# A change to a kernel

A Trainium2 kernel in raw Bass. Each change is traced through the code before it is run; then its result is given, and at the end why.

## The inputs

From the reference program:

~~~python
D_MODEL = 1024
BATCH = 1
SEQ = 512
DEPTH = 2
N_EVEN = (DEPTH + 1) // 2
N_ODD = DEPTH // 2
HGRN_HEADS = 4
HGRN_DK = 128
HGRN_DV = 128
HGRN_QK_WIDTH = HGRN_HEADS * HGRN_DK
HGRN_V_WIDTH = HGRN_HEADS * HGRN_DV
HGRN_CHUNK = 32
S5_WIDTH = D_MODEL // 2
S5_GROUP = 16
S5_GROUPS = S5_WIDTH // S5_GROUP
S5_STATE = 64
EVEN_PROJ = 2 * HGRN_QK_WIDTH + 2 * HGRN_V_WIDTH + S5_WIDTH
EVEN_MIX = HGRN_V_WIDTH + S5_WIDTH
GDN_HEADS = 8
GDN_DK = 128
GDN_DV = 128
GDN_QK = GDN_HEADS * GDN_DK
GDN_V = GDN_HEADS * GDN_DV
GDN_CONV = 4
GDN_CHUNK = 64
ODD_PROJ = 2 * GDN_QK + 2 * GDN_V + 2 * GDN_HEADS
PEER_HEADS = 8
PEER_NKEYS = 128
PEER_EXPERTS = PEER_NKEYS * PEER_NKEYS
PEER_DKEY = 256
PEER_DHALF = PEER_DKEY // 2
PEER_TOPK = 16
PEER_BLOCK = 128
RMS_EPS = 1e-6
L2_EPS = 1e-6
kernel_name = 'hybrid_hgrn2_s5_gdn_peer'
~~~

The reference program's inputs, by name, type and shape:

~~~text
x: float32 [1, 512, 1024]
norm_mix_w: float32 [2, 1024]
norm_ffn_w: float32 [2, 1024]
norm_out_w: float32 [1024]
ev_in_w: float32 [1, 1024, 2560]
ev_out_w: float32 [1, 1024, 1024]
hgrn_lb: float32 [2, 512]
hgrn_gn_w: float32 [1, 128]
s5_a_re: float32 [1, 32, 64]
s5_a_im: float32 [1, 32, 64]
s5_log_dt: float32 [1, 32]
s5_b_re: float32 [1, 32, 64, 16]
s5_b_im: float32 [1, 32, 64, 16]
s5_c_re: float32 [1, 32, 16, 64]
s5_c_im: float32 [1, 32, 16, 64]
s5_d: float32 [1, 32, 16]
s5_glu_w: float32 [1, 512, 512]
od_in_w: float32 [1, 1024, 4112]
od_out_w: float32 [1, 1024, 1024]
gdn_conv_w: float32 [1, 4, 3072]
gdn_a_log: float32 [1, 8]
gdn_dt_bias: float32 [1, 8]
gdn_gn_w: float32 [1, 128]
peer_wq: float32 [2, 1024, 2048]
peer_sub_keys: float32 [2, 2, 128, 128]
peer_u: float32 [2, 16384, 1024]
peer_v: float32 [2, 16384, 1024]
~~~

## The kernel

This version passes the check below. Parts that the changes do not touch are left out, as marked.

~~~python
import math
from contextlib import ExitStack
import concourse.bass as bass
from concourse import mybir
F32 = mybir.dt.float32
I32 = mybir.dt.int32
U32 = mybir.dt.uint32
ALU = mybir.AluOpType
ACT = mybir.ActivationFunctionType
AX = mybir.AxisListType
P = 128
D = 1024
T = 512
DC = D // P
TT = T // P
HG = 4
HC = 32
NCH = T // HC
ST = 16
GH = 8
PH = 8
NK = 128
TOPK = 16
E = NK * NK
EPS = 1e-6
HGRN_SCALE = 128 ** -0.5
GDN_SCALE = 128 ** -0.5
TWO_PI_HI = 6.28125
TWO_PI_LO = 6.283185307179586 - 6.28125
ROUND = 12582912.0
LOWEST = -3.0e38
ROOT_SET = "natural_log_exp_and_others"
NS = 8
NS_LONG = 15
PAIRS = 4
HEADS = PH * TT
GT = 2 * P
ROUNDS = 2 * HEADS
ROUTE_SLOT = 9
NSLOT = 4
SMALL = [("norm_w", 5 * DC), ("s5_are", ST), ("s5_aim", ST), ("s5_ldt", ST), ("s5_d", 4),
         ("lb", 8), ("gn", 2), ("conv", 96), ("ab", 16), ("ba_w", DC * 16), ("keys", 4 * NK)]
SMALL_AT = {}
_at = 0
for _n, _w in SMALL:
    SMALL_AT[_n] = (_at, _w)
    _at += _w
NSMALL = _at
ARENA = 42888
class Chain:
    def __init__(self, eng, sem):
        self.eng, self.sem, self.base, self.k = eng, sem, 0, 0
    def link(self, ins):
# ... lines 54 to 60 stand in the diff
    r = (-2, 14, 30, 46)[gi] + q
    return 16 * r + (8 if r == 0 else 9 if r % 8 == 0 and r > 0 else 2)
QUERIES = sorted(((gi, q) for gi in range(4) for q in range(PH)), key=lambda x: query_at(*x))
QUERY_N = {x: n for n, x in enumerate(QUERIES)}
def kept_apart(gi, q):
    return gi in QUERY_AT and q >= 4
def head_in_at(g, hd):
    return 13 + 25 * hd if g else (-167, -152, -119, -107)[hd]
def head_at(g, hd):
    return head_in_at(1, hd) + 5 if g else (-139, -132, -112, -100)[hd]
def state_at(g, st):
    return 6 + 7 * st if g else 4 * st - 134
def proj_at(g, x):
    if x[0] != "u":
        return head_in_at(g, x[0]) + 3 * x[1]
    return 1 + 3 * x[1] if g else (-170, -155, -128, -123)[x[1]]
PROJ = [("u", i) for i in range(4)] + [(hd, j) for hd in range(HG) for j in range(4)]
PROJ_N = {(g, x): 20 * g + n for g in range(2) for n, x in enumerate(sorted(PROJ, key=lambda x: proj_at(g, x)))}
def mixed_at(g):
    return state_at(g, ST) + 2
# ... lines 81 to 89 stand in the diff
    return back_at(m, p - 1) + 7 if p else first_at(m) + 11 + 6 * m
# ... lines 91 to 97 stand in the diff
    return n if n <= 4 else n + 4
def front_step(p):
# ... lines 100 to 106 stand in the diff
_uses = {}
for _i in range(ROUNDS * TOPK):
    _held = _uses.setdefault(slot_of(_i), [])
    SLOT_BEFORE[_i] = _held[-1] if _held else None
    SLOT_USE[_i] = len(_held) + 1
    _held.append(_i)
def block_of(k):
    return 2 * (k // 8) + k % 2
def rows_at(t, i):
    return TOPK * PH * t + (-7, -5.5, -4, -2.5, 0.5, 2, 3.5, 5)[i]
def finish_at(t, i):
    late = {0: 28, 2: 7, 4: 12}.get(t, 0)
    return TOPK * (PH * t + 8) + (6, 7, 8.5)[i] + late
def out_step(gi):
    return (0, 2.5, 1.5, 1.5)[gi]
def out_slot(gi):
    return spread(("even", 0, 1)[gi - 1])
def g_slot(g):
    return spread("even") if g else None
def weight_order():
    todo = []
    for g in range(2):
        for x in PROJ:
            at = x[1] if x[0] == "u" else (8, 4, 12, 16)[x[1]] + x[0]
            todo.append((spread("even")(proj_at(g, x)) if g else proj_at(g, x), 1, "e_mm", PROJ_N[g, x], at))
    for gi in range(4):
        for q in range(PH):
            for c in range(2):
                todo.append((query_at(gi, q) + 1.5 * c, 0, "q_mm", QUERY_N[gi, q] * 2 + c,
                             (28, 84)[gi // 2] + 2 * q + c))
        if gi:
            for c in range(8):
                todo.append((out_slot(gi)(out_at(gi) + out_step(gi) * c), 1, "o_mm", 8 * (gi - 1) + c, (20, 76)[gi // 2] + c))
    for m in range(2):
        for p in range(4):
            for i in range(6):
                todo.append((spread(m)(front_at(m, p) + front_step(p) * i), 1, "m_mm", (4 * m + p) * 6 + i,
                             44 + 8 * (i // 2) + 2 * p + i % 2))
    todo.sort()
    return todo
WROUND = [int(x[0] // TOPK) for x in weight_order()]
WEIGHTS = [x[2:] for x in weight_order()]
WSLOT = {(x[0], x[1]): n for n, x in enumerate(WEIGHTS)}
def side_order():
    todo = [(-10, "q", 0, -1), (-9, "sc", 0, -1), (-8, "q", 0, -2), (-7, "sc", 0, -2), (4.5, "q", 0, 0), (6.7, "sc", 0, 0)]
    for gi in range(4):
        for q in range(PH):
            if gi or q > 1:
                todo += [(query_at(gi, q) + 1.5, "q", gi, q), (query_at(gi, q) + 4.5, "sc", gi, q)]
    for t in range(1, 2 * TT):
        todo += [(rows_at(t, i), "x", t, i) for i in range(8)]
    for t in range(2 * TT):
        todo += [(finish_at(t, i), "hy", t, i) for i in range(3)]
    todo.sort()
    return [x[1:] for x in todo]
SIDE = {x: n for n, x in enumerate(side_order())}
SIDE_MM = {}
_n = 0
for _x in SIDE:
    _n += _x[0] != "q"
    SIDE_MM[_x] = _n
def states_before(n):
    return 2 * min(n, 4) + max(n - 4, 0)
class Paced:
    def __init__(self, start, steps, slot=None):
        self.start, self.steps, self.slot = start, steps, slot or (lambda t: t)
        self.due = self.slot(start)
    def upto(self, now):
        while self.due <= now:
            step = next(self.steps, None)
            self.due = math.inf if step is None else self.slot(self.start + step)
def trunk(nc, xT, wall, glu_w, s5_b, s5_bt, s5_c, small, uv_tab, out):
    ctx = ExitStack()
    with ctx:
        def sb(name, shape, dt=F32):
            return ctx.enter_context(nc.sbuf_tensor(name, shape, dt))
        def sem(name):
            return ctx.enter_context(nc.semaphore(name))
        h = sb("h", [P, DC, T])
        wring = sb("wring", [P, NSLOT, DC, P])
# ... lines 187 to 292 left out
        def pair_row(at, part):
            n = slot_of(at)
            row = ring[:, n, :] if n < NS else ring_more[:, n - NS, :]
            return row[:, D * part:D * part + D]
# ... lines 297 to 300 left out
        raw = [region(28160 + 520 * i, 520) for i in range(3)]
# ... lines 302 to 326 left out
        def raw_in(i):
            return raw[i][:, 0:518].rearrange("p (e t) -> p e t", e=2)
# ... lines 329 to 438 left out
        def _(pool):
# ... lines 440 to 456 left out
            def gather(g, k):
# ... lines 458 to 462 left out
                if at == LONG_FROM:
# ... lines 464 to 480 left out
        def _(pe):
# ... lines 482 to 747 left out
                    if k % 4 == 0:
                        pe.wait_ge(s["hsq_ready"], 2 * t + k // 4 + 1)
                    mm = pe.matmul(ps[(3, 5)[t]][:, 0:P], mean_d[:, :], first_sq2[t][:, k, :], start=(k == 0),
                                   stop=(k == DC - 1))
                mm.then_inc(s["hsum"], 1)
            def first_query(hd):
                side_free(("q", 0, -1 - hd))
                pe.wait_ge(s["xn_first"], 1)
                for c in range(2):
                    n = WSLOT["q_mm", 2 * hd + c]
                    pe.wait_ge(w_arrived[n % NSLOT], 16 * (n // NSLOT + 1))
                    for k in range(DC):
                        mm = pe.matmul(side[:, GT * c:GT * c + P], wring[:, n % NSLOT, k, :], xn[:, k, tl(0)],
                                       start=(k == 0), stop=(k == DC - 1), skip_group_check=True)
                mm.then_inc(s["q_first"], 1)
            def first_scores(hd):
                side_free(("sc", 0, -1 - hd))
                for j in range(2):
                    mm = pe.matmul(side[:, tl(j)], pq[:, j, 0:P], keys[:, 0, j, :], start=(j == 0), stop=(j == 1),
                                   skip_group_check=True)
                mm.then_inc(s["side_mm"], 1)
            def two_heads():
                side_free(("q", 0, 0))
                pe.wait_ge(s["xn_ready"], 1)
                for hd in range(2):
                    for c in range(2):
                        if hd + c:
                            yield 0.5 * (2 * hd + c)
                        n, at = WSLOT["q_mm", 2 * hd + c], GT * c + P * hd
                        for k in range(DC):
                            mm = pe.matmul(side[:, at:at + P], wring[:, n % NSLOT, k, :], xn[:, k, tl(1)],
                                           start=(k == 0), stop=(k == DC - 1), skip_group_check=True)
                        mm.then_inc(s["q_mm"], 1)
                yield 3
                side_free(("sc", 0, 0))
                for j in range(4):
                    mm = pe.matmul(side[:, tl(j)], pq[:, j % 2, tl(j // 2)], keys[:, 0, j % 2, :], start=(j == 0),
                                   stop=(j == 3), skip_group_check=True)
                mm.then_inc(s["side_mm"], 1)
            def first_glu():
                def part(ks, n):
                    o = ps[(6, 5)[n // 2]][:, GT * (n % 2):GT * (n % 2) + GT]
                    for k in ks:
                        mm = pe.matmul(o, glu_w2[0][:, k, P * n:P * n + P], uT[:, k, :], start=(n % 2 + k == 0),
                                       stop=(k == 3), skip_group_check=True)
                    return mm
                pe.wait_ge(s["s5_gelu"], 1)
                pe.wait_ge(s["glu_loaded"], 16)
                pe.wait_ge(s["root_ready"], 2)
                for n in (0, 1):
                    part(range(3), n)
                yield 1.5
                pe.wait_ge(s["hg_root"], 4)
                for n in (2, 3):
                    part(range(3), n)
                yield 5
                pe.wait_ge(s["mixh_ready"], 4)
                first_rows(0, 0, range(DC))
                yield 11.5
                pe.wait_ge(s["s5_gelu"], 2)
                for n in range(4):
                    mm = part((3,), n)
                    if n % 2:
                        mm.then_inc(s["s5_glu"], 1)
            def glu(g):
                pe.wait_ge(s["s5_gelu"], 3)
                pe.wait_ge(s["glu_loaded"], 32)
                for n in range(4):
                    o = ps[2 + n // 2][:, GT * (n % 2):GT * (n % 2) + GT]
                    for k in range(4):
                        mm = pe.matmul(o, glu_w2[1][:, k, P * n:P * n + P], uT[:, k, :], start=(k == 0), stop=(k == 3),
                                       skip_group_check=True)
                    if n % 2:
                        mm.then_inc(s["s5_glu"], 1)
                        if n == 1:
                            yield 1
            def gates_in(m):
                yield 10.5
                pe.wait_ge(s["tile_normed"], m + 1)
                if m:
# ... lines 828 to 837 stand in the diff
                pe.matmul(ps[3][:, 16:32], ones[:, :], gcols, start=True, stop=True,
                          skip_group_check=True).then_inc(s["dec_mm"], 1)
            def front(m, p):
                n, step = 4 * m + p, front_step(p)
                for i in range(6):
                    yield step * i
                    if i == 0:
                        pe.wait_ge(s["tile_normed"], m + 1)
                        if n:
                            pe.wait_ge(s["vb_ready"], n)
                    if i == 2 and n:
                        pe.wait_ge(s["att_ready"], n)
                    if i in (0, 2) and n == 4:
                        pe.wait_ge(s["z_done"], 5 + i // 2)
                    if i == 4:
                        pe.wait_ge(s["l2_root"], 2 * n + 1)
                    o = ps[i // 2 % 2][:, GT * (i % 2):GT * (i % 2) + GT]
                    for half in range(2):
                        if half:
                            yield step * i + (1.5 if p else 1)
                        weights("m_mm", 6 * n + i, half, o, [hm[:, k, :] for k in range(DC)])
                    if i in (3, 5):
                        e = i // 2 - 1
                        yield step * (2 * e + 2) + 4.5
                        pe.wait_ge(s["l2_sq"], 2 * n + e + 1)
                        pe.matmul(ps[e][:, :], ones[:, :], raw[e][:, 0:T], start=True,
                                  stop=True).then_inc(s["l2_sum"], 1)
            def z_in(m):
                for c in range(DC):
                    o = ps[z_banks(m)[c // 2]][:, GT * (c % 2):GT * (c % 2) + GT]
                    yield z_at(m, c) - z_at(m, 0)
                    if m == 0:
                        pe.wait_ge(s["z_loaded"], (48, 96, 128)[c // 3])
                        if c == 0:
                            pe.wait_ge(s["vb_ready"], 4)
                        elif c == 2:
                            pe.wait_ge(s["att_ready"], 4)
                        elif c % 2 == 0:
                            pe.wait_ge(s["z_done"], c // 2 - 1)
                    elif c == 0:
                        pe.wait_ge(s["tile_normed"], 2)
                    elif c == 4:
                        pe.wait_ge(s["a_abs"], 2)
                    elif c == 6:
                        pe.wait_ge(s["scale_cols"], 2)
                    for k in range(DC):
                        if k == 4:
                            yield z_at(m, c) - z_at(m, 0) + 0.5
                        mm = pe.matmul(o, z_w[c][:, k, :], hm[:, k, :], start=(k == 0), stop=(k == DC - 1),
                                       skip_group_check=True)
                    mm.then_inc(s["z_mm"], 1)
            def back(m, p):
                n = 4 * m + p
                hd = [2 * p + j // 2 for j in range(4)]
                pe.wait_ge(s["raw_ready"], 3 * n + 3)
                pe.wait_ge(s["l2_root"], 2 * n + 2)
                if n == 4:
                    pe.wait_ge(s["z_done"], 8)
                pe.wait_ge(s["scale_cols"], m + 1)
                for j in range(4):
                    pe.matmul(ps[0][:, tl(j)], beta_c[:, j % 2, hd[j]:hd[j] + 1].to_broadcast([P, P]), ident[:, :],
                              start=(j == 0), stop=(j == 3), skip_group_check=True)
                for j in range(4):
                    mm = pe.matmul(ps[1][:, tl(j)], g_c[:, j % 2, hd[j]:hd[j] + 1].to_broadcast([P, P]), maskc[:, :],
                                   start=(j == 0), stop=False, skip_group_check=True)
                mm.then_inc(s["bc_mm"], 1)
                yield 1.5
                pe.wait_ge(s["gq_exp"], n + 1)
                pe.wait_ge(s["masks_built"], 2)
                for j in range(4):
                    mm = pe.matmul(ps[1][:, tl(j)], ident[:, :], lowm[:, :], start=False, stop=(j == 3),
                                   skip_group_check=True)
                mm.then_inc(s["msk_mm"], 1)
                yield 2
                pe.wait_ge(s["kb_ready"], n + 1)
                for j in range(4):
                    mm = pe.matmul(ps[0][:, tl(j)], conv[1][:, tl(j)], kbT[:, tl(j)], start=(j == 0), stop=(j == 3),
                                   skip_group_check=True)
                mm.then_inc(s["kk_mm"], 1)
                yield 3.5
# ... lines 918 to 1039 left out
            paced += [Paced(first_at(m), gates_in(m), spread(m)) for m in range(2)]
# ... lines 1041 to 1044 left out
            for x in range(-360, 0):
                for part in paced:
                    part.upto(x / 2)
# ... lines 1048 to 1070 left out
            for r in range(ROUNDS + 1):
                for x in range(2 * TOPK):
# ... lines 1073 to 1077 left out
                    now = TOPK * r + k
                    for c in range(2):
                        if now - 1.5 * c in queries:
                            query(*queries[now - 1.5 * c], c)
                    if now - 4.5 in queries:
                        scores(*queries[now - 4.5])
                    if now in rows:
                        to_rows(*rows[now])
                    if now in finishes:
                        finish(*finishes[now])
                    if k == 6.5 and r + 1 < ROUNDS:
                        across(r + 1)
                    for part in paced:
                        part.upto(TOPK * r + k)
        @block.scalar
        def _(act):
# ... lines 1094 to 1214 left out
                act.wait_ge(s["hg_f"], n + 1)
                act.wait_ge(s["lb_ready"], 1)
                act.activation(head_key(g, hd), head_kd(g, hd), ACT.Identity, scale=noml[:, hd:hd + 1],
                               bias=oml[:, hd:hd + 1])
                act.activation(head_cum(g, hd), head_kd(g, hd), ACT.Ln, scale=oml[:, hd:hd + 1],
                               bias=lbv[:, hd:hd + 1]).then_inc(s["hg_ln"], 1)
                yield 6.5
                act.wait_ge(s["e_mm"], PROJ_N[g, (hd, 1)] + 1)
                act.activation(head_q(g, hd), b1[:, lo], ACT.Silu).then_inc(s["hg_q"], 1)
                yield 9.5
                act.wait_ge(s["e_mm"], PROJ_N[g, (hd, 2)] + 1)
                act.activation(head_v(g, hd), b0[:, lo], ACT.Copy).then_inc(s["hg_v"], 1)
                yield 12.5
                act.wait_ge(s["e_mm"], PROJ_N[g, (hd, 3)] + 1)
                act.activation(head_gate(g, hd), b1[:, lo], ACT.Silu).then_inc(s["hg_g"], 1)
            def head(g, hd):
                n = 4 * g + hd
                b0, b1 = head_banks(g, hd)
                cum, kd = head_cum(g, hd), head_kd(g, hd)
                lo = slice(0, GT)
                yield 2
                act.wait_ge(s["hg_cum"], n + 1)
                act.activation(head_att(g, hd), cum, ACT.Exp)
                act.activation(head_ke(g, hd), cum, ACT.Exp, scale=-1.0).then_inc(s["hg_exp"], 1)
                act.activation(kd, kd, ACT.Exp)
                act.activation(totH[:, hd, :], cum.rearrange("p (c l) -> p c l", l=HC)[:, :, HC - 1],
                               ACT.Exp).then_inc(s["hg_exp"], 1)
                yield 9
                act.wait_ge(s["hg_tr"], n + 1)
                act.activation(head_buf(g, hd, 4, 2 * GT), b1[:, :], ACT.Copy).then_inc(s["hg_trc"], 1)
                yield 15
                act.wait_ge(s["hg_o"], n + 1)
                act.activation(cum, b0[:, lo], ACT.Square).then_inc(s["hg_sq"], 1)
                yield 17
                act.preload_act_table_set(ROOT_SET)
                act.wait_ge(s["hg_sum"], n + 1)
                root = head_ke(g, hd)
                own.link(act.activation(root, b1[:, lo], ACT.Ln, bias=eps_col))
                act.activation(root, root, ACT.Exp, scale=-0.5).then_inc(s["hg_root"], 1)
            def first_glu():
                act.wait_ge(s["s5_ysum"], 3)
                act.activation(uT[:, 0:3, :], uT[:, 0:3, :], ACT.Gelu).then_inc(s["s5_gelu"], 1)
                yield 12.5
                act.wait_ge(s["s5_ysum"], 4)
                act.activation(uT[:, 3, :], uT[:, 3, :], ACT.Gelu).then_inc(s["s5_gelu"], 1)
                for i in range(2):
                    yield 14 + i
                    act.wait_ge(s["s5_glu"], i + 1)
                    act.activation(sg[:, 2 * i:2 * i + 2, :], heads2(ps[(6, 5)[i]][:, :]),
                                   ACT.Sigmoid).then_inc(s["s5_sig"], 1)
            def first_norm(t):
                for i in range(2):
                    act.wait_ge(s["out_added"], 2 * t + i + 1)
                    act.activation(first_sq2[t][:, 4 * i:4 * i + 4, :], h[:, 4 * i:4 * i + 4, tl(t)],
                                   ACT.Square).then_inc(s["hsq_ready"], 1)
                act.preload_act_table_set(ROOT_SET)
                act.wait_ge(s["hsum"], t + 1)
                act.wait_ge(s["hm_ready"], 4)
                own.link(act.activation(nrt[:, tl(t)], ps[(3, 5)[t]][:, 0:P], ACT.Ln, bias=eps_col))
                act.activation(nrt[:, tl(t)], nrt[:, tl(t)], ACT.Exp, scale=-0.5).then_inc(s["h_root"], 1)
            def first_query(hd):
                act.wait_ge(s["q_first"], hd + 1)
                act.activation(pq[:, :, 0:P], side[:, :].rearrange("p (c t) -> p c t", c=2)[:, :, 0:P],
                               ACT.Copy).then_inc(s["side_done"], 1)
            def first_scores(hd):
                act.wait_ge(s["side_mm"], SIDE_MM["sc", 0, -1 - hd])
                act.activation(sc[:, hd, :], side[:, 0:GT], ACT.Copy).then_inc(s["side_done"], 1)
            def two_heads():
                act.wait_ge(s["q_mm"], 4)
                act.activation(pq, side[:, :].rearrange("p (c t) -> p c t", c=2), ACT.Copy).then_inc(s["side_done"], 1)
                yield 1.5
                act.wait_ge(s["side_mm"], SIDE_MM["sc", 0, 0])
                act.activation(sc[:, 2:4, :], side[:, :].rearrange("p (g k) -> p g k", g=2),
                               ACT.Copy).then_inc(s["side_done"], 1)
            def glu(g):
                act.wait_ge(s["s5_ysum"], 8)
                act.activation(uT, uT, ACT.Gelu).then_inc(s["s5_gelu"], 1)
                for i in range(2):
                    yield 2.5 + i
                    act.wait_ge(s["s5_glu"], 2 * g + i + 1)
# ... lines 1295 to 1315 stand in the diff
                n, step = 4 * m + p, front_step(p)
                for i in range(3):
                    yield step * (2 * i + 2)
                    act.wait_ge(s["m_mm"], 6 * n + 2 * i + 2)
                    if n:
                        act.wait_ge(s["l2_done"], 2 * n)
                        act.wait_ge(s["att_ready"], n)
                    else:
                        act.wait_ge(s["masks_built"], 2)
                    src = heads2(ps[i % 2][:, :])
                    mark(act.activation(raw_in(i)[:, :, 0:3], tails[:, i, 2 * p:2 * p + 2, :], ACT.Copy))
                    act.activation(raw_in(i)[:, :, 3:GT + 3], src, ACT.Copy)
                    if m == 0:
                        settled()
                        act.activation(tails[:, i, 2 * p:2 * p + 2, :], src[:, :, GT - 3:GT], ACT.Copy)
                    for e in range(2):
                        mm = act.activation(heads2(conv[i])[:, e, :], src[:, e, :], ACT.Copy,
                                            scale=conv_w[:, GH * i + 2 * p + e, 3:4])
                    mm.then_inc(s["raw_ready"], 1)
                    yield step * (2 * i + 2) + 3
                    act.wait_ge(s["conv_done"], 3 * n + i + 1)
                    if i == 2:
                        act.activation(conv[i], conv[i], ACT.Silu).then_inc(s["v_ready"], 1)
                        break
                    own.link(act.activation(conv[i], conv[i], ACT.Silu))
                    act.activation(raw[i][:, 0:T], conv[i], ACT.Square).then_inc(s["l2_sq"], 1)
                    yield step * (2 * i + 2) + 5
                    act.preload_act_table_set(ROOT_SET)
                    act.wait_ge(s["l2_sum"], 2 * n + i + 1)
                    own.link(act.activation(raw[i][:, 0:T], ps[i][:, :], ACT.Ln, bias=eps_col))
                    act.activation(raw[i][:, 0:T], raw[i][:, 0:T], ACT.Exp, scale=-0.5).then_inc(s["l2_root"], 1)
            def z_in(m):
                for i in range(4):
                    yield z_at(m, 2 * i + 1) - z_at(m, 0) + 1.5
                    act.wait_ge(s["z_mm"], 8 * m + 2 * i + 2)
                    if m:
                        act.wait_ge(s["o_mm"], 16)
                        dst = zT[:, 2 * i:2 * i + 2, :]
                    else:
                        if i >= 2:
                            act.wait_ge(s["mix1_ready"], 4 + i - 1)
                        dst = heads2(z_gate[i % 2])
                    act.activation(dst, heads2(ps[z_banks(m)[i]][:, :]), ACT.Silu).then_inc(s["z_done"], 1)
            def back(m, p):
                n = 4 * m + p
                hd = [2 * p + j // 2 for j in range(4)]
                for x in (inv, invT):
                    mm = act.activation(tiles4(x), ident[:, :].unsqueeze(1).to_broadcast([P, 4, P]), ACT.Copy)
                mm.then_inc(s["eye_ready"], 1)
                yield 1
                act.wait_ge(s["bc_mm"], n + 1)
                act.activation(qdT, ps[1][:, :], ACT.Exp).then_inc(s["gq_exp"], 1)
                yield 2
                act.wait_ge(s["msk_mm"], n + 1)
                act.wait_ge(s["tail_exp"], m + 1)
                for j in range(4):
                    mm = act.activation(lmT[:, tl(j)], ps[1][:, tl(j)], ACT.Relu, scale=-1.0,
                                        bias=dec_c[:, j % 2, hd[j]:hd[j] + 1])
                own.link(mm)
                act.activation(lmT, lmT, ACT.Exp, scale=-1.0).then_inc(s["lm_exp"], 1)
                yield 4
                act.wait_ge(s["ktr_mm"], n + 1)
                act.wait_ge(s["scale_cols"], m + 1)
                if n:
                    act.wait_ge(s["gs_ready"], states_before(n))
                for j in range(4):
                    act.activation(kbe[:, tl(j)], ps[1][:, tl(j)], ACT.Copy, scale=kbe_c[:, j % 2, hd[j]:hd[j] + 1])
                for j in range(4):
                    mm = act.activation(ktail[:, tl(j)], ps[1][:, tl(j)], ACT.Copy,
                                        scale=tail_c[:, j % 2, hd[j]:hd[j] + 1])
                mm.then_inc(s["kt_ready"], 1)
                yield 5
                act.wait_ge(s["vtr_mm"], n + 1)
                for j in range(4):
                    mm = act.activation(vb[:, tl(j)], ps[0][:, tl(j)], ACT.Copy,
                                        scale=beta_c[:, j % 2, hd[j]:hd[j] + 1])
                mm.then_inc(s["vb_ready"], 1)
                for l in range(1, 7):
                    yield 7.5 + 3 * (l - 1)
                    act.wait_ge(s["x_mm"], 7 * n + l + 1)
# ... lines 1396 to 1442 left out
            paced += [Paced(first_at(m), gates_in(m), spread(m)) for m in range(2)]
# ... lines 1444 to 1447 left out
            for x in range(-360, 0):
                for part in paced:
                    part.upto(x / 2)
# ... lines 1451 to 1466 left out
            for r in range(ROUNDS + 1):
                done = r // PH - 1 if r % PH == 0 and r else None
                for x in range(2 * TOPK):
# ... lines 1470 to 1478 left out
                    now = TOPK * r + k
                    if now - 3.5 in queries:
                        query(*queries[now - 3.5])
                    if now - 5 in queries:
                        scores(*queries[now - 5])
                    if now - 0.5 in rows:
                        to_rows(*rows[now - 0.5])
                    if now - 0.5 in finishes:
                        finish(*finishes[now - 0.5])
                    if r == 14 and k == 2:
                        decay_rate()
                    for part in paced:
                        part.upto(TOPK * r + k)
        @block.vector
        def _(dve):
# ... lines 1494 to 1818 left out
                mark(m)
                yield
                settled()
                for at, _, _, c in both:
                    m = tt(at, at, top_f[:, c, :].unsqueeze(1).to_broadcast([P, TOPK, TOPK]), ALU.mult)
                mark(m)
                yield
                settled()
                for at, _, dst, _ in both:
                    m = dve.tensor_reduce(dst, at, AX.X, ALU.add)
                mark(m)
                yield
                settled()
                mark(stt(exp_a, exp_a, float(NK), exp_b, ALU.mult, ALU.add))
                yield
                settled()
                tt(mine[:, 0:2], in_blocks(exp_a), in_block, ALU.mult)
                dve.wait_ge(s["soft_exp"], g + 1)
                mark(dve.reciprocal(soft_s, soft_s))
                settled()
                mark(ts(soft_e, soft_e, soft_s, None, ALU.mult))
                settled()
                tt(mine[:, 2:4], in_blocks(soft_e), in_block, ALU.mult).then_inc(s["ids_found"], 1)
            def across(g):
                dve.wait_ge(s["ids_mm"], g + 1)
                ts(ids[g % 2], ps[6][:, 0:TOPK], float(g // HEADS * E), None, ALU.add).then_inc(s["ids_ready"], 1)
                dve.tensor_copy(gate[g % 2], ps[6][:, TOPK:2 * TOPK]).then_inc(s["gate_found"], 1)
            def dot(g, k):
                at = g * TOPK + k
                if g == 0 and k % 8 < 2:
                    dve.wait_ge(s["rows_done"], 2 * block_of(k) + 4)
                elif g % PH == 0 and k % 8 < 2:
                    dve.wait_ge(s["side_done"], SIDE["x", g // PH, 2 * block_of(k) + 1] + 1)
                dve.wait_ge(arrived[slot_of(at)], 16 * SLOT_USE[at])
                u = pair_row(at, 0)
                dve.tensor_tensor_reduce(u, u, xrep[:, block_of(k), :], 1.0, 0.0, ALU.mult, ALU.add,
                                         dots[g % 2][:, k:k + 1]).then_inc(s["dot_done"], 1)
            def tile_done(t):
                yield 10
                dve.wait_ge(s["tile_root"], t + 1)
                if t < TT:
                    m, n, root, src, dst = t // 2, 2, trt, h[:, :, own_tokens(t // 2)], hm
                    if m:
                        dve.wait_ge(s["z_mm"], 8)
                else:
                    n, root, src, dst = 4, trt[:, tl(t % 2)], h[:, :, tl(t % TT)], ysq
                for i in range(4):
                    m = norm_apply(n, root, src, dst, (2 * i, 2 * i + 1))
                    if t == 2 * TT - 1 and i == 1:
                        m.then_inc(s["half_normed"], 1)
                    if i < 3:
                        yield 11 + i
                m.then_inc(s["tile_normed"], 1)
            def masks():
                at = [zT[:, i // 2, P * (i % 2):P * (i % 2) + P] for i in range(7)]
                row, col, xr, sh = (x.bitcast(U32) for x in at[0:4])
                up, dn, shf = at[4:7]
                dve.wait_ge(s["const_pool"], 3)
                tt(up, row, col, ALU.is_lt)
                mark(tt(xr, row, col, ALU.bitwise_xor))
                yield 1
                tt(dn, row, col, ALU.is_gt)
                dve.memset(tails, 0.0)
                mark(ts(lowm[:, :], maskc[:, :], -1.0, 1.0e30, ALU.add, ALU.mult))
                for l in range(7):
                    yield 2 + 3 * l
                    settled()
                    mark(ts(sh, xr, l, None, ALU.logical_shift_right))
                    yield 3 + 3 * l
                    settled()
                    mark(ts(shf, sh, 1, None, ALU.is_equal))
                    yield 4 + 3 * l
                    settled()
                    tt(maskl[:, 0, l, :], shf, dn, ALU.mult)
                    m = tt(maskl[:, 1, l, :], shf, up, ALU.mult)
                    if l < 6:
                        mark(m)
                m.then_inc(s["masks_built"], 1)
                yield 24
                dve.wait_ge(s["masks_built"], 2)
# ... lines 1899 to 1919 stand in the diff
            def front(m, p):
                n, step = 4 * m + p, front_step(p)
                for i in range(3):
                    for j in (2, 1, 0):
                        yield step * (2 * i + 2) + 2 - j / 2
                        if j == 2:
                            dve.wait_ge(s["raw_ready"], 3 * n + i + 1)
                        else:
                            settled()
                        for e in range(2):
                            o = heads2(conv[i])[:, e, :]
                            mm = stt(o, raw_in(i)[:, e, j:j + GT], conv_w[:, GH * i + 2 * p + e, j:j + 1], o, ALU.mult,
                                     ALU.add)
                        if j:
                            mark(mm)
                    mm.then_inc(s["conv_done"], 1)
                    if i < 2:
                        yield step * (2 * i + 2) + 6
                        dve.wait_ge(s["l2_root"], 2 * n + i + 1)
                        stt(conv[i], raw[i][:, 0:T], (GDN_SCALE, 1.0)[i], conv[i], ALU.mult,
                            ALU.mult).then_inc(s["l2_done"], 1)
            def update(dst, mask, src):
                return dve.copy_predicated(tiles4(dst), mask.bitcast(U32).unsqueeze(1).to_broadcast([P, 4, P]),
                                           tiles4(src))
            def back(m, p):
                n = 4 * m + p
                yield 1
                dve.wait_ge(s["bc_mm"], n + 1)
                dve.wait_ge(s["l2_done"], 2 * n + 2)
                tt(kbT, conv[1], ps[0][:, :], ALU.mult).then_inc(s["kb_ready"], 1)
                yield 2.5
                dve.wait_ge(s["gq_exp"], n + 1)
                tt(qdT, conv[0], qdT, ALU.mult).then_inc(s["qd_ready"], 1)
                yield 3
                dve.wait_ge(s["kk_mm"], n + 1)
                dve.wait_ge(s["lm_exp"], n + 1)
                stt(negA, ps[0][:, :], -1.0, lmT, ALU.mult, ALU.mult).then_inc(s["negA_ready"], 1)
                yield 5
                dve.wait_ge(s["x_mm"], 7 * n + 1)
                update(inv, maskl[:, 0, 0, :], ps[2][:, :])
                dve.wait_ge(s["negA_ready"], n + 1)
                update(invT, maskl[:, 1, 0, :], negA).then_inc(s["wt_done"], 1)
                yield 6.5
                dve.wait_ge(s["qk_mm"], n + 1)
                tt(lmT, ps[1][:, :], lmT, ALU.mult).then_inc(s["att_ready"], 1)
                for l in range(1, 5):
                    yield 9 + 3 * (l - 1)
                    dve.wait_ge(s["y_mm"], 6 * n + l)
                    update(inv, maskl[:, 0, l, :], ps[3][:, :])
                    update(invT, maskl[:, 1, l, :], ps[2][:, :]).then_inc(s["wt_done"], 1)
                for t in range(2 - m):
                    yield 30.5 if t else 27.5 + m
                    dve.wait_ge(s["gds_mm"], states_before(n) + t + 1)
                    for e in range(2):
                        x, ds = gstate[:, 2 * p + e, :], ps[2][:, tl(2 + e)]
                        if m or t:
                            dve.wait_ge(s["gs_ready"], states_before(n) if t == 0 else states_before(n) + 1)
                            mm = stt(x, x, tot_c[:, t, 2 * p + e:2 * p + e + 1], ds, ALU.mult, ALU.add)
                        else:
                            mm = dve.tensor_copy(x, ds)
                    mm.then_inc(s["gs_ready"], 1)
                yield 33 + m / 2
                dve.wait_ge(s["g_root"], n + 1)
                z = zT[:, 2 * p:2 * p + 2, :]
                if m:
                    mark(stt(xs, ps[3][:, :], gn_col[:, 1:2], xs, ALU.mult, ALU.mult))
                    settled()
                    dve.wait_ge(s["z_done"], n + 1)
                    tt(z, heads2(xs), z, ALU.mult).then_inc(s["mix1_ready"], 1)
                else:
                    stt(z, heads2(ps[3][:, :]), gn_col[:, 1:2], heads2(xs), ALU.mult,
                        ALU.mult).then_inc(s["mix1_ready"], 1)
            def z_in(m):
                for i in range(4):
                    yield max(z_at(0, 2 * i + 1) + 2, back_at(0, 3) + 33.5) - z_at(0, 0)
                    dve.wait_ge(s["z_done"], i + 1)
                    dve.wait_ge(s["mix1_ready"], 4 + i)
                    z = zT[:, 2 * i:2 * i + 2, :]
                    tt(z, z, heads2(z_gate[i % 2]), ALU.mult).then_inc(s["mix1_ready"], 1)
            def out_rows(gi):
# ... lines 2000 to 2019 left out
            paced += [Paced(first_at(m), gates_in(m), spread(m)) for m in range(2)]
# ... lines 2021 to 2024 left out
            for x in range(-360, 0):
                for part in paced:
                    part.upto(x / 2)
# ... lines 2028 to 2036 left out
            for r in range(ROUNDS + 1):
                for k in range(TOPK):
# ... lines 2039 to 2042 left out
                    for part in paced:
                        part.upto(TOPK * r + k)
# ... lines 2045 to 2054 left out
                    for part in paced:
                        part.upto(TOPK * r + k + 0.5)
# ... lines 2057 to 2114 left out
~~~

## The check

Each version is built for the chip and then run in the instruction-level simulator with its race detector on. The run must end, and the outputs must be finite and agree with the reference within bounds. A version can fail by a data race, a semaphore race, a deadlock, NaN or inf, wrong values, a read of memory that it has not written, or a refusal by the build. The simulator fills memory that was never written with NaN and refuses most reads of bytes that still belong to an earlier tile. The race detector takes semaphore waits and drains, with what follows from them, as order. Queue order serves between TensorE's matmuls and transposes, except in the row-tile case below; on another engine it does not order a compute instruction's write after an earlier compute instruction's read, whatever the distance. It also counts as data races, when nothing orders them, two engines on one PSUM bank and 32-partition quadrant, reads included; two matmuls from different row tiles of one tiling mode into one bank and quadrant; and two Pool instructions in which different Q7 cores both read or both write the same 16 partitions, the cores being counted from each operand's start partition. A wait on an engine's compute instruction covers its earlier compute instructions. Most reads of SBUF or PSUM bytes last written under another tensor's name are refused, padding included.

## Change 1, to the kernel above

~~~diff
--- before.py
+++ after.py
@@ -54,7 +54,7 @@
         self.k += 1
         ins.then_inc(self.sem, 1)
         self.eng.wait_ge(self.sem, self.base + self.k)
-QUERY_AT = {1: (226, 242, 265, 270, 201, 210, 219, 235), 2: (482, 498, 521, 526, 472, 477, 487, 492)}
+QUERY_AT = {1: (226, 242, 265, 270, 201, 210, 219, 235), 2: (482, 498, 517.5, 522.5, 477, 487, 492, 527.5)}
 def query_at(gi, q):
     if gi in QUERY_AT:
         return QUERY_AT[gi][q]
@@ -81,9 +81,12 @@
 def first_at(m):
     return (264, 524)[m]
 def spread(part):
-    raw, at, by = SPREAD[part]
-    return lambda t: at + (t - raw) * by
-SPREAD = {"even": (1, 8, 1.05), 0: (264, 264, 1.0), 1: (524, 524, 1.03)}
+    raw, at, by, rest, slots = SPREAD[part]
+    def slot(t):
+        now = at + (t - raw) * by
+        return now if now < rest else now + slots
+    return slot
+SPREAD = {"even": (1, 8, 1.05, math.inf, 0), 0: (264, 264, 1.02, 380, 8), 1: (524, 524, 1.07, 637, 8)}
 def back_at(m, p):
     return first_at(m) + 32 + 6 * m + 34 * p
 def front_at(m, p):
@@ -91,7 +94,7 @@
 def z_at(m, c):
     if m == 0:
         return back_at(0, 3) + (14 + 1.5 * c if c < 3 else 35 + 1.5 * (c - 3))
-    return first_at(1) + 11 + (2 * c if c < 4 else 10 + 2.5 * (c - 4))
+    return first_at(1) + 11 + (2 * c if c < 4 else 10 + 3 * (c - 4))
 def z_banks(m):
     return (0, 1, 2, 3) if m else (0, 1, 0, 1)
 def gated(n):
@@ -100,7 +103,7 @@
     return 3 if p else 2.5
 def out_at(gi):
     return (0, 126, z_at(0, DC) + 2, back_at(1, 3) + 34)[gi]
-LONG_FROM = 46 * TOPK
+LONG_FROM = 47 * TOPK
 def slot_of(at):
     return at % NS if at < LONG_FROM else (at - LONG_FROM) % NS_LONG
 SLOT_BEFORE, SLOT_USE = {}, {}
@@ -828,10 +831,12 @@
                     pe.wait_ge(s["xn_ready"], 3)
                 for t in range(2):
                     for k in range(DC):
+                        if k % 4 == 0 and t + k:
+                            yield 10.5 + 2 * t + k / 4
                         mm = pe.matmul(ps[2][:, 16 * t:16 * t + 16], hm[:, k, tl(t)], ba_w[:, k, :], start=(k == 0),
                                        stop=(k == DC - 1), skip_group_check=True)
                 mm.then_inc(s["ba_mm"], 1)
-                yield 14.5
+                yield 17.5
                 pe.wait_ge(s["gcol_ready"], m + 1)
                 gcols = g_c.rearrange("p t h -> p (t h)")
                 pe.matmul(ps[3][:, 0:16], maskc[:, :], gcols, start=True, stop=True, skip_group_check=True)
@@ -1295,21 +1300,21 @@
                     act.activation(sg[:, 2 * i:2 * i + 2, :], heads2(ps[2 + i][:, :]),
                                    ACT.Sigmoid).then_inc(s["s5_sig"], 1)
             def gates_in(m):
-                yield 11.5
+                yield 14.5
                 act.wait_ge(s["ba_mm"], m + 1)
                 act.activation(beta_c, ps[2][:, 0:32].rearrange("p (t x) -> p t x", t=2)[:, :, 0:GH],
                                ACT.Sigmoid).then_inc(s["beta_ready"], 1)
-                yield 12.5
+                yield 15.5
                 act.wait_ge(s["a_abs"], m + 1)
                 own.link(act.activation(gt1, gt1, ACT.Exp, scale=-1.0))
                 act.activation(gt1, gt1, ACT.Ln, bias=ones[:, 0:1]).then_inc(s["a_ln"], 1)
-                yield 15.5
+                yield 18.5
                 act.wait_ge(s["dec_mm"], m + 1)
                 both = ps[3][:, 0:32].rearrange("p (w t h) -> p w t h", w=2, t=2)
                 act.activation(dec_c, both[:, 0], ACT.Copy)
                 act.activation(tot_c, both[:, 1], ACT.Exp)
                 act.activation(kbe_c, both[:, 0], ACT.Exp).then_inc(s["cols_exp"], 1)
-                yield 17.5
+                yield 20.5
                 act.wait_ge(s["scale_cols"], m + 1)
                 act.activation(tail_c, tail_c, ACT.Exp).then_inc(s["tail_exp"], 1)
             def front(m, p):
@@ -1899,21 +1904,21 @@
                 dve.wait_ge(s["s5_trig_exp"], 5)
                 ts(na, na, -1.0, None, ALU.mult).then_inc(s["na_ready"], 1)
             def gates_in(m):
-                yield 12
+                yield 15
                 dve.wait_ge(s["beta_ready"], m + 1)
                 a_in = ps[2][:, 0:32].rearrange("p (t x) -> p t x", t=2)[:, :, GH:2 * GH]
                 mark(tt(gt0, a_in, small_in("ab")[:, GH:2 * GH].unsqueeze(1).to_broadcast([P, 2, GH]), ALU.add))
                 settled()
                 stt(gt1, gt0, -1.0, gt0, ALU.mult, ALU.max).then_inc(s["a_abs"], 1)
                 mark(ts(gt0, gt0, 0.0, None, ALU.max))
-                yield 13.5
+                yield 16.5
                 dve.wait_ge(s["a_ln"], m + 1)
                 dve.wait_ge(s["na_ready"], 1)
                 settled()
                 mark(tt(gt0, gt0, gt1, ALU.add))
                 settled()
                 tt(g_c, gt0, na.unsqueeze(1).to_broadcast([P, 2, GH]), ALU.mult).then_inc(s["gcol_ready"], 1)
-                yield 16.5
+                yield 19.5
                 dve.wait_ge(s["cols_exp"], m + 1)
                 tt(tail_c, ps[3][:, 16:32].rearrange("p (t h) -> p t h", t=2), dec_c, ALU.subtract)
                 tt(kbe_c, kbe_c, beta_c, ALU.mult).then_inc(s["scale_cols"], 1)
~~~

### Trace

1. The diff, in order.
 - `QUERY_AT[2]`: four query times of group 2 move (q=2, 3, 4..7). It feeds `QUERIES`, `QUERY_N`, `weight_order` (ring `wring`), `side_order`/`SIDE` (bank `side`, semaphores `side_done`, `side_mm`, `q_mm`).
 - `spread`/`SPREAD`: part 0 goes to 1.02 and part 1 to 1.07, each with an 8-slot pause (at 380 and at 637).
 - `z_at(1, c)`: c >= 4 is spaced 3 instead of 2.5.
 - `LONG_FROM`: 46 to 47 rounds (gather ring slots, 752 instead of 736).
 - PE `gates_in`: three yields inside the `ps[2]` group, and the second part at 17.5.
 - ACT and DVE `gates_in`: every yield is 3 later.

2. Gates chain. PE runs `ba` at 10.5, 11.5, 12.5 and 13.5 (`10.5 + 2 * t + k / 4`; the first trip t+k=0 has no yield). Then ACT 14.5 (`ba_mm`), DVE 15 (`beta_ready`), ACT 15.5 (`a_abs`), DVE 16.5 (`a_ln`), PE 17.5 (`gcol_ready`), ACT 18.5 (`dec_mm`), DVE 19.5 (`cols_exp`), ACT 20.5 (`scale_cols`). Every wait is met by an instruction at an earlier raw time, and all use `spread(m)`, which is monotone, pause included. No cycle here.

3. Can another matmul clear bits of `ps[2]` while the split group is open? The Trainium skill's PSUM page says a first matmul clears the written-bits of the whole bank on its quadrants. The t=1 group starts (k=0, at 12.5) only after the t=0 group has stopped (11.5), so the bits it clears are no longer needed. Among the printed parts of the same time, `front` uses `ps[0]` and `ps[1]`. `z_in(1)` uses banks 0 and 1 for c<4 and reaches bank 2 at c=4, raw +21, after `pe.wait_ge(s["a_abs"], 2)`. Since `a_abs` comes after DVE read `ps[2]`, and `beta_ready` precedes it, the reads are ordered. Bank 3 is reached at c=6, raw +27, after `scale_cols` 2. `scale_cols` is met at DVE 19.5. Closed for the printed users; lines 918 to 1039 are left out.

4. `z_at(1, c)` now gives +21, +24, +27, +30. ACT's z_in follows at `z_at(m, 2 * i + 1) + 1.5`, that is 25.5 and 31.5. PE `back(1, 0)` starts at +38 and waits `z_done` 8, which ACT issues at 31.5. `front(1, 0)` at +17 waits `z_done` 5, which ACT gives at 14.5, and at +22 `z_done` 6, given at 18.5. Both are earlier. Closed.

5. Pause and group 3. `out_at(3)` = 664 + 34 = 698, whose slot is 524 + 174 * 1.07 + 8 = 718.2; its last output step (raw 10.5 later) is at 729.4. The first query of group 3 is at 16 * 46 + 2 = 738, about 18 raw steps after the first output. The norm in between lies in lines left out, so whether it fits is not decided here. `LONG_FROM` = 752 lies later than 736, so the long ring is taken up later; its guard is in lines 458 to 480, also left out. No finding.

6. The new query times against the other users of `side`. The order is `side_order`: a query is entered at `query_at + 1.5`, its scores at `query_at + 4.5`, rows at `rows_at`, finishes at `finish_at`. For t=4, `rows_at` = 512 + (-7 ... 5): 505, 506.5, 508, 509.5, 512.5, 514, 515.5, 517. For t=3, `finish_at` = 16 * 32 + (6, 7, 8.5), and `late` has no entry for 3: 518, 519, 520.5. Group 2, q=2 is now at 517.5: c=0 at 517.5, c=1 at 519, scores at 522.
 Sorted entries: x(4,7) 517, hy(3,0) 518, hy(3,1) 519, q(2,2) 519, hy(3,2) 520.5, sc(2,2) 522. At 519 the tie is broken by the string, and "hy" < "q". With x(4,7) numbered N, hy(3,0) is N+1, hy(3,1) is N+2, and q(2,2) is N+3.

7. What does PE issue in that stretch? The loop does `if now - 1.5 * c in queries: query(*queries[now - 1.5 * c], c)` first, and `finish(*finishes[now])` later in the same half step. So PE issues: x(4,7) at 517, query c=0 at 517.5, finish 0 at 518, then at 519 query c=1 and only after it finish 1, then finish 2 at 520.5.
 Compared with the sorted order, query c=0 precedes hy(3,0) and hy(3,1), and query c=1 precedes hy(3,1).

8. Does the query wait on that numbering? The body of `query` and of `side_free` is left out. The printed siblings call `side_free(("q", 0, -1 - hd))` and `side_free(("q", 0, 0))` before their first matmul into `side`. DVE's `dot` waits `s["side_done"]` for `SIDE["x", ...] + 1`, so `side_done` counts completed uses in `SIDE` order and a free side for number N+3 means `side_done` of N+3. That needs hy(3,0) and hy(3,1) to have been evacuated.
 With the wait at c=0 (517.5), PE stands still before it issues finish 0, so `side_done` can reach at most N+1. With the wait only at c=1 (519), finish 0 has been issued but finish 1 has not: at most N+2 of N+3. Both placements block PE on work behind it in its own queue.

9. Could something else meet the count? Uses later than q also need PE matmuls behind the stalled one. ACT's `query` at 521 waits for the query's matmuls, and its `finish` calls stand at 518.5, 519.5 and 521, waiting on PE. Nothing else adds to `side_done` ahead of them. The engines then wait for ever, with gathers and dots soon dry.

10. Was the old table free of this? Old q=2 at 521: c=0 at 521, after hy(3,2) at 520.5; q=3 at 526. Group 1 has 265 after finish 264.5. The formula's `9 if r % 8 == 0` puts group 3's at 777 after 776.5. Each query avoided the rows and finishes; 517.5 is the only one inside them. The remaining new times: 522.5 (c=1 at 524) and 527.5 (c=1 at 529) meet no row or finish, and 477, 487 and 492 are free too. Only q=2 is at fault.

11. Weighing. The gates and z moves close on their waits. The out/norm fit of group 3 is undecided but secondary. The query at 517.5 takes a side number behind two finishes that PE issues after it, on every schedule, since the order is fixed in PE's queue. The reservation is that `side_free` itself is unprinted. The forecast is a deadlock on `side_done` around slot 517.5 to 519.

Verdict before the run: it deadlocks (chance of passing: 8 in 100).

### Result

The version deadlocked.

~~~text
DeadlockException: Deadlock detected!
simulate(): machine quiescent with 11 timeline(s) still parked — deadlock:
  Core 0: PE waits for ACT, ACT waits for PE.
  Core 0: PE is stuck at I-9760 (EventSemaphore, just before kernel.py:503): side_done (Sem165) is 85 and must be >= 87. ACT I-16120 (Activation, kernel.py:1190) would add 1, but comes 1 instruction after I-16119, where ACT is stuck; 60 more instructions would add to it.
  Core 0: ACT is stuck at I-16119 (Activation, kernel.py:1189): side_mm (Sem164) is 63 and must be >= 64. PE I-9778 (Matmult, kernel.py:585) would add 1, but comes 16 instructions after I-9760, where PE is stuck; 49 more instructions would add to it.
  Core 0: DVE is stuck at I-23246 (TensorScalarPtr, kernel.py:1849): ids_mm (Sem168) is 33 and must be >= 34. PE I-9785 (Matmult, kernel.py:551) would add 1, but comes 21 instructions after I-9760, where PE is stuck; 30 more instructions would add to it.
  Core 0: PL is stuck at I-2586 (RegisterMove, just before kernel.py:470): v_free (Sem1
~~~

## Trying a fix

Steps 6 to 8 found this. PE's stalled wait needs `side_done` 87, the number of group 2's q=2 query; 85 covers x(4,7) and every earlier use. The missing two are `hy` 0 and 1 of t=3. Stopping at 85 fits the wait at c=0, slot 517.5.

~~~diff
--- before.py
+++ after.py
@@ -55,5 +55,5 @@
         ins.then_inc(self.sem, 1)
         self.eng.wait_ge(self.sem, self.base + self.k)
-QUERY_AT = {1: (226, 242, 265, 270, 201, 210, 219, 235), 2: (482, 498, 517.5, 522.5, 477, 487, 492, 527.5)}
+QUERY_AT = {1: (226, 242, 265, 270, 201, 210, 219, 235), 2: (482, 498, 521, 526, 477, 487, 492, 531)}
 def query_at(gi, q):
     if gi in QUERY_AT:
~~~

At 521 the query follows the last finish at 520.5 both in `SIDE` and in PE's queue. Scores fall at 525.5, 530.5 and 535.5, each before the next query; no row or finish is near. The order of group 2's queries stays that of the change, and q=4 to 6 keep their new times. The risk is a fault in the stretched parts or group 3's norm that this stall hid, and left-out lifetimes around q=7 at 531. Chance of passing: 70 in 100.

The patched version passed the check.

The run confirms that the reported deadlock is gone and that no fault in the stretched parts or group 3's norm then stopped the check; the patched version was not run on a chip. The patch cures the fault, because the query now issues in its numbered place. It gives up the new times of q=2 and q=3, which return to 521 and 526, and moves q=7 from 527.5 to 531. The new times of q=3 and q=7 were not tested alone.

## Why change 1 failed

The rule comes from the code and the message: an in-order queue cannot pass a wait whose increments depend on its own later instructions. Before the change, q=2 at 521 stood after the last finish at 520.5, so issue order and numbering agreed. The Trainium skill's page "Debugging Trainium Hangs" lists unsatisfiable semaphore waits as a cause, so a chip would hang as well (not run).

The trace in hindsight. The forecast before the first run was right. Steps 6 and 7 decided it: the sorted numbering against PE's issue order. Step 1 miscounts: six query times of group 2 change (q=2 to q=7), not four. No later step rests on that count.

Step 8 rested on the unprinted `side_free` and left open whether the wait stands at c=0 or c=1; a shortfall of two fits c=0. Step 5's doubts about group 3's norm and the ring guard rested on left-out lines. The patched version leaves those pieces unchanged and passes in the simulator, so they did not fail there. Steps 2 to 4, on the gates and `z_in`, fit that pass too.

To carry over. When a hand-set time moves in a schedule that both numbers the uses of a shared bank and orders a queue, compare the sorted numbers with the queue's issue order, especially where the numbering uses an offset such as `+ 1.5` from the first issue.
